# A change to a kernel

A Trainium2 kernel in Tile for eight cores. Each change is traced through the code before it is run; then its result is given, and at the end why.

## The inputs

From the reference program:

~~~python
D_MODEL = 1024
BATCH = 1
SEQ = 1024
DEPTH = 1
SSM_D_INNER = D_MODEL
SSM_HEAD_DIM = 64
SSM_HEADS = SSM_D_INNER // SSM_HEAD_DIM
SSM_GROUPS = 4
SSM_STATE = 128
SSM_CONV = 4
SSM_CHUNK = 128
SSM_CONV_DIM = SSM_D_INNER + 2 * SSM_GROUPS * SSM_STATE
ATT_D = D_MODEL
ATT_HEAD_DIM = 64
ATT_HEADS = ATT_D // ATT_HEAD_DIM
ATT_BLOCK = 128
RMS_EPS = 1e-6
IN_SPLITS = (SSM_D_INNER, SSM_CONV_DIM, SSM_HEADS, ATT_D, ATT_D, ATT_D, ATT_HEADS, ATT_D, D_MODEL, D_MODEL)
IN_COLS = SSM_D_INNER + SSM_CONV_DIM + SSM_HEADS + 4 * ATT_D + ATT_HEADS + 2 * D_MODEL
kernel_name = 'hybrid_ssd_fox_gated_merge'
_drawn_inputs = setup_float32
def setup_float32(seed: int = 0) -> dict:
    key = jax.random.key(0)
    ks = jax.random.split(key, 16)
    f32 = jnp.float32
    nl = DEPTH
    nrm = jax.random.normal
    x = nrm(ks[0], (BATCH, SEQ, D_MODEL), f32)
    pre_norm_g = 1.0 + 0.05 * nrm(ks[1], (nl, D_MODEL), f32)
    w_in = nrm(ks[2], (nl, D_MODEL, IN_COLS), f32) * D_MODEL ** -0.5
    conv_w = nrm(ks[3], (nl, SSM_CONV, SSM_CONV_DIM), f32) * SSM_CONV ** -0.5
    conv_b = 0.02 * nrm(ks[4], (nl, SSM_CONV_DIM), f32)
    dt0 = jnp.exp(jax.random.uniform(ks[5], (nl, SSM_HEADS), f32, minval=math.log(1e-3), maxval=math.log(1e-1)))
    dt_bias = dt0 + jnp.log(-jnp.expm1(-dt0))
    a_log = jnp.log(jax.random.uniform(ks[6], (nl, SSM_HEADS), f32, minval=1.0, maxval=16.0))
    d_skip = 1.0 + 0.1 * nrm(ks[7], (nl, SSM_HEADS), f32)
    ssm_norm_g = 1.0 + 0.05 * nrm(ks[8], (nl, SSM_D_INNER), f32)
    fgate_b = jax.random.uniform(ks[9], (nl, ATT_HEADS), f32, minval=1.0, maxval=4.0)
    w_branch_ssm = nrm(ks[10], (nl, SSM_D_INNER, D_MODEL), f32) * SSM_D_INNER ** -0.5
    w_branch_att = nrm(ks[11], (nl, ATT_D, D_MODEL), f32) * ATT_D ** -0.5
    w_out = nrm(ks[12], (nl, D_MODEL, D_MODEL), f32) * D_MODEL ** -0.5
    post_norm_g = 1.0 + 0.05 * nrm(ks[13], (nl, D_MODEL), f32)
    return {'x': x, 'pre_norm_g': pre_norm_g, 'w_in': w_in, 'conv_w': conv_w, 'conv_b': conv_b,
            'dt_bias': dt_bias, 'a_log': a_log, 'd_skip': d_skip, 'ssm_norm_g': ssm_norm_g,
            'fgate_b': fgate_b, 'w_branch_ssm': w_branch_ssm, 'w_branch_att': w_branch_att,
            'w_out': w_out, 'post_norm_g': post_norm_g}
def setup_float32(seed=0):
    import zlib
    import numpy as np
    out = dict(_drawn_inputs(seed))
    spreads = {}
    factors = {'conv_b': 2.977}
    for name, (base, spread) in spreads.items():
        noise = np.random.default_rng([zlib.crc32(name.encode()), seed]).standard_normal(out[name].shape)
        drawn = base * np.exp(spread * noise) if base else spread * noise
        out[name] = __import__('jax').numpy.asarray(drawn.astype(out[name].dtype))
    for name, factor in factors.items():
        out[name] = (out[name] * factor).astype(out[name].dtype)
    return out
def setup_inputs():
    return {k: jnp.asarray(v).astype(jnp.bfloat16) for k, v in setup_float32(0).items()}
~~~

## The kernel

This version passes the check below.

~~~python
import concourse.bass as bass
import concourse.tile as tile
from concourse import mybir
F32 = mybir.dt.float32
BF = mybir.dt.bfloat16
ACT = mybir.ActivationFunctionType
ALU = mybir.AluOpType
AX = mybir.AxisListType
T = 1024
KT = 8
EPS = 1e-6
O_Z, O_XS, O_B, O_C, O_DT = 0, 1024, 2048, 2560, 3072
O_Q, O_K, O_V, O_F, O_ZA, O_GS, O_GA = 3088, 4112, 5136, 6160, 6176, 7200, 8224
def input_shard_spec():
    c8 = ("core_a", "core_b", "hbm")
    return {
        "dt_bias": (None, c8),
        "a_log": (None, c8),
        "d_skip": (None, c8),
        "fgate_b": (None, c8),
    }
def kernel(tc: tile.TileContext, ins: dict, outs: list) -> None:
    nc = tc.nc
    x, w_in, out = ins["x"], ins["w_in"], outs[0]
    pid = nc.partition_id()
    grp = pid // 2
    groups = [list(range(8))]
    with (
        tc.sbuf_pool(name="sb", bufs=1) as sb,
        tc.psum_pool(name="ps", bufs=1) as ps,
    ):
        _n = [0]
        def S(shape, dt=BF, tag=None, bufs=1):
            _n[0] += 1
            return sb.tile(shape, dt, name=f"t{_n[0]}", tag=tag or f"t{_n[0]}", bufs=bufs)
        def P1(shape=(128, 512), dt=F32):
            _n[0] += 1
            return ps.tile(list(shape), dt, name=f"p{_n[0]}", tag="b1", bufs=2)
        def PM(shape=(128, 512), dt=F32):
            _n[0] += 1
            return ps.tile(list(shape), dt, name=f"p{_n[0]}", tag="mm", bufs=2)
        def P2(shape=(128, 1024), dt=F32):
            _n[0] += 1
            return ps.tile(list(shape), dt, name=f"p{_n[0]}", tag="b2", bufs=2)
        x2 = x[0]
        win = w_in[0]
        def load_cols(eng, off, n, idx, width=None, tag=None):
            t = S([128, KT, width or n], tag=tag)
            eng.dma_start(
                out=t[:, :, 0:n],
                in_=win[:, bass.ds(idx * n + off, n)].rearrange("(k p) c -> p k c", p=128),
            )
            return t
        xb = [S([128, 1024], BF, tag=f"pk{b}", bufs=2) for b in range(8)]
        for b in range(8):
            (nc.sync if b % 2 == 0 else nc.scalar).dma_start(out=xb[b][:], in_=x2[b * 128:(b + 1) * 128, :])
        ident = S([128, 128])
        nc.vector.memset(ident[:], 0.0)
        nc.gpsimd.affine_select(out=ident[:], in_=ident[:], compare_op=ALU.not_equal, fill=1.0, base=0, pattern=[[-1, 128]], channel_multiplier=1)
        pre_g = S([128, KT], F32)
        nc.gpsimd.dma_start(out=pre_g[:], in_=ins["pre_norm_g"][0].rearrange("(k p) -> p k", p=128))
        wv = load_cols(nc.sync, O_V, 128, pid, width=132)
        nc.gpsimd.dma_start(out=wv[:, :, 128:130], in_=win[:, bass.ds(pid * 2 + O_DT, 2)].rearrange("(k p) c -> p k c", p=128))
        nc.gpsimd.dma_start(out=wv[:, :, 130:132], in_=win[:, bass.ds(pid * 2 + O_F, 2)].rearrange("(k p) c -> p k c", p=128))
        hp = S([128, 6], F32)
        for i, nm_ in enumerate(("dt_bias", "fgate_b", "a_log")):
            nc.gpsimd.dma_start(out=hp[:, 2 * i:2 * i + 2], in_=ins[nm_][0:1, :].to_broadcast([128, 2]))
        w_q = load_cols(nc.sync, O_Q, 128, pid, tag="w_q")
        w_k = load_cols(nc.sync, O_K, 128, pid, tag="w_k")
        sm16 = S([128, 16])
        for i, (off, idx) in enumerate([(0, pid), (1024, grp), (1536, grp)]):
            nc.sync.dma_start(out=sm16[:, i * 4:i * 4 + 4], in_=ins["conv_w"][0][:, bass.ds(idx * 128 + off, 128)].rearrange("j c -> c j"))
            nc.sync.dma_start(out=sm16[:, 12 + i:13 + i], in_=ins["conv_b"][0][bass.ds(idx * 128 + off, 128)].unsqueeze(1))
        for h in range(2):
            nc.sync.dma_start(out=sm16[h * 64:(h + 1) * 64, 15:16], in_=ins["d_skip"][0:1, h:h + 1].to_broadcast([64, 1]))
        w_xs = load_cols(nc.sync, O_XS, 128, pid, tag="w_xs")
        w_B = load_cols(nc.sync, O_B, 128, grp, tag="w_B")
        w_C = load_cols(nc.sync, O_C, 128, grp, tag="w_C")
        w_z = load_cols(nc.sync, O_Z, 128, pid, tag="w_z")
        w_za = load_cols(nc.sync, O_ZA, 128, pid, tag="w_za")
        tri = S([128, 128])
        nc.vector.memset(tri[:], 0.0)
        nc.gpsimd.affine_select(out=tri[:], in_=tri[:], compare_op=ALU.is_gt, fill=1.0, base=0, pattern=[[-1, 128]], channel_multiplier=1)
        mask_qk = S([128, 128])
        nc.vector.memset(mask_qk[:], 0.0)
        nc.gpsimd.affine_select(out=mask_qk[:], in_=mask_qk[:], compare_op=ALU.is_ge, fill=-1e30, base=0, pattern=[[-1, 128]], channel_multiplier=1)
        mask_kq = S([128, 128])
        nc.vector.memset(mask_kq[:], 0.0)
        nc.gpsimd.affine_select(out=mask_kq[:], in_=mask_kq[:], compare_op=ALU.is_ge, fill=-1e30, base=0, pattern=[[1, 128]], channel_multiplier=-1)
        sng = S([128, KT], F32)
        nc.gpsimd.dma_start(out=sng[:], in_=ins["ssm_norm_g"][0].rearrange("(k p) -> p k", p=128))
        pg_b = S([128, 1024])
        nc.sync.dma_start(out=pg_b[:], in_=ins["post_norm_g"][0:1, :].to_broadcast([128, 1024]))
        w_g = S([128, KT, 2048])
        for k in range(0, KT, 2):
            nc.sync.dma_start(out=w_g[:, k:k + 2, :], in_=win[k * 128:(k + 2) * 128, O_GS:O_GS + 2048].rearrange("(k p) c -> p k c", p=128))
        w_bs = S([128, KT, 1024])
        w_ba = S([128, KT, 1024])
        for t, nm_ in ((w_bs, "w_branch_ssm"), (w_ba, "w_branch_att")):
            for k in range(0, KT, 4):
                nc.sync.dma_start(out=t[:, k:k + 4, :], in_=ins[nm_][0][k * 128:(k + 4) * 128, :].rearrange("(k p) c -> p k c", p=128))
        x_own = S([128, 1024])
        nc.sync.dma_start(out=x_own[:], in_=x2[bass.ds(pid * 128, 128), :])
        nhalf = S([128, 8], F32)
        nc.vector.memset(nhalf[:], -0.5)
        warm = S([128, 1], F32)
        nc.vector.memset(warm[:], 0.0)
        nc.scalar.activation(warm[:], warm[:], ACT.Exp)
        trif = S([128, 128], F32)
        nc.vector.tensor_copy(trif[:], tri[:])
        onesf = S([128, 128], F32)
        nc.vector.memset(onesf[:], 1.0)
        ones = S([128, 128])
        nc.vector.memset(ones[:], 1.0)
        vx = S([128, 8, 2, 65])
        nc.vector.memset(vx[:, :, :, 64], 1.0)
        lfp = S([128, 8, 2], F32)
        nc.vector.memset(lfp[:, 0, :], 0.0)
        QA = [S([128, T]) for _ in range(2)]
        KA = [S([128, T]) for _ in range(2)]
        for h in range(2):
            nc.vector.memset(QA[h][64:97, :], 0.0)
            nc.vector.memset(KA[h][64:97, :], 0.0)
            nc.vector.memset(QA[h][64:67, :], 1.0)
            nc.vector.memset(KA[h][96:97, :], 1.0)
        raws = [S([128, 3 + T]) for _ in range(3)]
        for r_ in raws:
            nc.vector.memset(r_[:, 0:3], 0.0)
        ys_r = S([128, 8, 128])
        ya_r = S([128, 8, 128])
        hT = S([128, KT, T], tag="hT")
        ssx = S([128, 8], F32)
        rsx = S([128, 8], F32)
        junk_a = S([128, 1024], tag="junk")
        junk_v = S([128, 1024], tag="yt")
        for b in range(8):
            if b % 2 == 0:
                nc.scalar.activation(junk_a[:], xb[b][:], ACT.Square, accum_out=ssx[:, b:b + 1])
            else:
                nc.vector.scalar_tensor_tensor(out=junk_v[:], in0=xb[b][:], scalar=1.0, in1=xb[b][:], op0=ALU.mult, op1=ALU.mult, accum_out=ssx[:, b:b + 1])
                sl = slice(b - 1, b + 1)
                nc.vector.tensor_scalar(out=rsx[:, sl], in0=ssx[:, sl], scalar1=1024.0 * EPS, scalar2=None, op0=ALU.add)
                nc.gpsimd.tensor_tensor(out=rsx[:, sl], in0=rsx[:, sl], in1=nhalf[:, 0:2], op=ALU.pow)
                for bb in (b - 1, b):
                    nc.vector.tensor_scalar(out=xb[bb][:], in0=xb[bb][:], scalar1=rsx[:, bb:bb + 1], scalar2=32.0, op0=ALU.mult, op1=ALU.mult)
        def transposes(half):
            for k in range(KT):
                pt = (P1 if k % 2 else PM)((128, 512), BF)
                for j in range(4):
                    nc.tensor.transpose(pt[:, j * 128:(j + 1) * 128], xb[half * 4 + j][:, k * 128:(k + 1) * 128], ident[:])
                dst = hT[:, k, half * 512:(half + 1) * 512]
                if k % 2 == 0:
                    nc.scalar.activation(dst, pt[:], ACT.Copy, scale=pre_g[:, k:k + 1])
                else:
                    nc.vector.tensor_scalar(out=dst, in0=pt[:], scalar1=pre_g[:, k:k + 1], scalar2=None, op0=ALU.mult)
        def proj(w, half):
            p = PM()
            for k in range(KT):
                nc.tensor.matmul(p[:], lhsT=w[:, k, :], rhs=hT[:, k, half * 512:(half + 1) * 512], start=(k == 0), stop=(k == KT - 1))
            return p
        u = S([128, 8, 4], F32)
        for half in range(2):
            transposes(half)
            for b in range(half * 4, half * 4 + 4):
                pv = PM()
                for k in range(KT):
                    nc.tensor.matmul(pv[:, 0:132], lhsT=hT[:, k, b * 128:(b + 1) * 128], rhs=wv[:, k, :], start=(k == 0), stop=(k == KT - 1))
                nc.vector.tensor_tensor(out=u[:, b, :], in0=pv[:, 128:132], in1=hp[:, 0:4], op=ALU.add)
                nc.scalar.copy(vx[:, b, :, 0:64], pv[:, 0:128].rearrange("p (h d) -> p h d", h=2))
            sl = slice(half * 512, (half + 1) * 512)
            p = proj(w_q, half)
            nc.scalar.activation(QA[0][0:64, sl], p[0:64, :], ACT.Copy, scale=0.125)
            nc.vector.tensor_scalar(out=QA[1][0:64, sl], in0=p[64:128, :], scalar1=0.125, scalar2=None, op0=ALU.mult)
            p = proj(w_k, half)
            nc.scalar.copy(KA[0][0:64, sl], p[0:64, :])
            nc.vector.tensor_copy(KA[1][0:64, sl], p[64:128, :])
        ua = S([128, 32], F32)
        uf = u[:].rearrange("p b c -> p (b c)")
        nc.scalar.activation(ua[:], uf, ACT.Abs)
        nc.scalar.activation(ua[:], ua[:], ACT.Exp, scale=-1.0)
        nc.scalar.activation(ua[:], ua[:], ACT.Ln, bias=1.0)
        aexp = S([128, 2], F32)
        nc.scalar.activation(aexp[:], hp[:, 4:6], ACT.Exp)
        ua3 = ua[:].rearrange("p (b c) -> p b c", c=4)
        dt = S([128, 8, 2], F32)
        lf = S([128, 8, 2], F32)
        nc.vector.scalar_tensor_tensor(out=lf[:], in0=u[:, :, 2:4], scalar=0.0, in1=ua3[:, :, 2:4], op0=ALU.min, op1=ALU.subtract)
        for b in range(1, 8):
            nc.vector.tensor_tensor(out=lfp[:, b, :], in0=lfp[:, b - 1, :], in1=lf[:, b - 1, :], op=ALU.add)
        nc.vector.scalar_tensor_tensor(out=dt[:], in0=u[:, :, 0:2], scalar=0.0, in1=ua3[:, :, 0:2], op0=ALU.max, op1=ALU.add)
        da = S([128, 8, 2], F32)
        for h in range(2):
            nc.vector.tensor_scalar(out=da[:, :, h], in0=dt[:, :, h], scalar1=aexp[:, h:h + 1], scalar2=-1.0, op0=ALU.mult, op1=ALU.mult)
        def split(src, n, parts):
            res, cur = [], src
            for i in range(parts):
                hi = S([128, n])
                nc.vector.tensor_copy(hi[:], cur)
                res.append(hi)
                if i + 1 < parts:
                    nxt = S([128, n], F32)
                    nc.vector.tensor_tensor(out=nxt[:], in0=cur, in1=hi[:], op=ALU.subtract)
                    cur = nxt[:]
            return res
        pf = P1()
        nc.tensor.matmul(pf[:, 0:16], lhsT=trif[:], rhs=lf[:].rearrange("p b h -> p (b h)"), start=True, stop=False)
        nc.tensor.matmul(pf[:, 0:16], lhsT=onesf[:], rhs=lfp[:].rearrange("p b h -> p (b h)"), start=False, stop=True)
        nf = S([128, 16], F32)
        nc.vector.tensor_scalar(out=nf[:], in0=pf[:, 0:16], scalar1=-1.0, scalar2=None, op0=ALU.mult)
        n3 = split(nf[:], 16, 3)
        nfs = S([128, 2, 8, 3])
        for i in range(3):
            nc.vector.tensor_copy(nfs[:, :, :, i], n3[i][:].rearrange("p (b h) -> p h b", h=2))
        for h in range(2):
            pr = P2()
            for b in range(8):
                nc.tensor.matmul(pr[64:67, b * 128:(b + 1) * 128], lhsT=nfs[:, h, b, :], rhs=ident[:], start=True, stop=True)
            nc.scalar.copy(KA[h][64:67, :], pr[64:67, :])
        sm = S([128, 16], F32)
        nc.vector.tensor_copy(sm[:], sm16[:])
        dg = S([128, 12, 128])
        for i in range(3):
            for j in range(4):
                nc.vector.tensor_scalar(out=dg[:, i * 4 + j, :], in0=ident[:], scalar1=sm[:, i * 4 + j:i * 4 + j + 1], scalar2=None, op0=ALU.mult)
        daf = da[:].rearrange("p b h -> p (b h)")
        dtf = dt[:].rearrange("p b h -> p (b h)")
        d2 = split(daf, 16, 2)
        pcs = P1()
        for i in range(2):
            nc.tensor.matmul(pcs[:, 0:16], lhsT=tri[:], rhs=d2[i][:], start=(i == 0), stop=(i == 1))
        cs = S([128, 16], F32)
        nc.vector.tensor_copy(cs[:], pcs[:, 0:16])
        seg = S([128, 2, T], F32, tag="seg")
        ecs = S([128, 2, T])
        te = S([128, 16], F32)
        dec = S([128, 16], F32)
        for h in range(2):
            for half in range(2):
                pb = P1()
                for c4 in range(4):
                    c = half * 4 + c4
                    for i in range(2):
                        nc.tensor.matmul(pb[:, c4 * 128:(c4 + 1) * 128], lhsT=d2[i][:, c * 2 + h:c * 2 + h + 1].to_broadcast([128, 128]), rhs=tri[:], start=(i == 0), stop=(i == 1))
                nc.scalar.activation(ecs[:, h, half * 512:(half + 1) * 512], pb[:], ACT.Exp)
                for c4 in range(4):
                    c = half * 4 + c4
                    j = c * 2 + h
                    nc.vector.tensor_scalar(out=seg[:, h, c * 128:(c + 1) * 128], in0=pb[:, c4 * 128:(c4 + 1) * 128], scalar1=cs[:, j:j + 1], scalar2=0.0, op0=ALU.subtract, op1=ALU.min)
                ends = pb[:].rearrange("p (c l) -> p c l", l=128)[:, :, 127]
                cs_v = cs[:].rearrange("p (c h) -> p h c", h=2)[:, h, half * 4:(half + 1) * 4]
                nc.vector.tensor_tensor(out=te[:].rearrange("p (c h) -> p h c", h=2)[:, h, half * 4:(half + 1) * 4], in0=ends, in1=cs_v, op=ALU.subtract)
                nc.vector.tensor_copy(dec[:].rearrange("p (c h) -> p h c", h=2)[:, h, half * 4:(half + 1) * 4], ends)
        nc.scalar.activation(te[:], te[:], ACT.Exp)
        nc.scalar.activation(dec[:], dec[:], ACT.Exp)
        decay = S([128, 2, T], tag="dcy")
        for h in range(2):
            nc.scalar.activation(decay[:, h, :], seg[:, h, :], ACT.Exp)
        w2 = S([128, 16], F32)
        nc.vector.tensor_tensor(out=w2[:], in0=te[:], in1=dtf, op=ALU.mult)
        szT = S([128, T])
        szaT = S([128, T])
        nm = [S([128, 8]) for _ in range(2)]
        def maxpass(h, qb):
            p = P2()
            w = (qb + 1) * 128
            for c0 in range(0, w, 512):
                c1 = min(w, c0 + 512)
                last = c1 == w
                nc.tensor.matmul(p[:, c0:c1], lhsT=QA[h][0:67, qb * 128:(qb + 1) * 128], rhs=KA[h][0:67, c0:c1], start=True, stop=not last)
                if last:
                    nc.tensor.matmul(p[:, qb * 128:w], lhsT=ident[:], rhs=mask_qk[:], start=False, stop=True)
            nc.vector.tensor_reduce(out=nm[h][:, qb:qb + 1], in_=p[:, 0:w], op=ALU.max, axis=AX.X, negate=True)
        conv = [S([128, T]) for _ in range(3)]
        for i, w in enumerate((w_xs, w_B, w_C)):
            for half in range(2):
                p = proj(w, half)
                nc.scalar.copy(raws[i][:, 3 + half * 512:3 + (half + 1) * 512], p[:])
                if i * 2 + half < 4:
                    maxpass(0, i * 4 + half * 2)
                    maxpass(0, i * 4 + half * 2 + 1)
            for half in range(2):
                pc = P1()
                for j in range(4):
                    nc.tensor.matmul(pc[:], lhsT=dg[:, i * 4 + j, :], rhs=raws[i][:, j + half * 512:j + half * 512 + 512], start=(j == 0), stop=(j == 3))
                nc.scalar.activation(conv[i][:, half * 512:(half + 1) * 512], pc[:], ACT.Silu, bias=sm[:, 12 + i:13 + i])
        xsT, BT, CT = conv
        def maxrow(h):
            pm = P2()
            for b in range(8):
                nc.tensor.matmul(pm[96:97, b * 128:(b + 1) * 128], lhsT=nm[h][:, b:b + 1], rhs=ident[:], start=True, stop=True)
            nc.vector.tensor_copy(QA[h][96:97, :], pm[96:97, :])
        ptx = P1((128, 1024), BF)
        for c in range(8):
            nc.tensor.transpose(ptx[:, c * 128:(c + 1) * 128], xsT[:, c * 128:(c + 1) * 128], ident[:])
        xdt = S([128, 16, 64], tag="w_xs")
        xde = S([128, 16, 64], tag="w_B")
        px3 = ptx[:].rearrange("p (c f) -> p c f", f=64)
        nc.vector.tensor_tensor(out=xde[:], in0=px3, in1=w2[:].unsqueeze(2).to_broadcast([128, 16, 64]), op=ALU.mult)
        nc.vector.tensor_tensor(out=xdt[:], in0=px3, in1=dtf.unsqueeze(2).to_broadcast([128, 16, 64]), op=ALU.mult)
        ptb = P1((128, 1024), BF)
        for c in range(8):
            nc.tensor.transpose(ptb[:, c * 128:(c + 1) * 128], BT[:, c * 128:(c + 1) * 128], ident[:])
        Bt = S([128, 1024], tag="w_C")
        nc.scalar.copy(Bt[:], ptb[:])
        G, CE = decay, ecs
        cbm = S([128, T], tag="w_q")
        for half in range(2):
            pcb = P1()
            for c4 in range(4):
                c = half * 4 + c4
                nc.tensor.matmul(pcb[:, c4 * 128:(c4 + 1) * 128], lhsT=BT[:, c * 128:(c + 1) * 128], rhs=CT[:, c * 128:(c + 1) * 128], start=True, stop=True)
            nc.vector.tensor_tensor(out=cbm[:, half * 512:(half + 1) * 512].rearrange("p (c l) -> p c l", l=128), in0=pcb[:].rearrange("p (c l) -> p c l", l=128), in1=tri[:].unsqueeze(1).to_broadcast([128, 4, 128]), op=ALU.mult)
        nc.gpsimd.tensor_tensor(out=CE[:, 1, :], in0=CT[:], in1=ecs[:, 1, :], op=ALU.mult)
        nc.vector.tensor_tensor(out=CE[:, 0, :], in0=CT[:], in1=ecs[:, 0, :], op=ALU.mult)
        psts = [P1(), P1()]
        for c in range(8):
            nc.tensor.matmul(psts[c // 4][:, (c % 4) * 128:(c % 4 + 1) * 128], lhsT=Bt[:, c * 128:(c + 1) * 128], rhs=xde[:, 2 * c:2 * c + 2, :].rearrange("p a b -> p (a b)"), start=True, stop=True)
        prevf = S([128, 8, 128], F32, tag="tg")
        prevb = S([128, 8, 128], tag="w_k")
        nc.vector.tensor_copy(prevf[:, 1, :], psts[0][:, 0:128])
        for c in range(2, 8):
            for h in range(2):
                hs = slice(h * 64, (h + 1) * 64)
                j = (c - 1) * 2 + h
                nc.vector.scalar_tensor_tensor(out=prevf[:, c, hs], in0=prevf[:, c - 1, hs], scalar=dec[:, j:j + 1], in1=psts[(c - 1) // 4][:, (c - 1) % 4 * 128 + h * 64:(c - 1) % 4 * 128 + (h + 1) * 64], op0=ALU.mult, op1=ALU.add)
        nc.vector.tensor_copy(prevb[:, 1:8, :], prevf[:, 1:8, :])
        for h in range(2):
            nc.vector.tensor_tensor(out=G[:, h, :], in0=cbm[:], in1=decay[:, h, :], op=ALU.mult)
        for w, o in ((w_z, szT), (w_za, szaT)):
            for half in range(2):
                p = proj(w, half)
                nc.scalar.activation(o[:, half * 512:(half + 1) * 512], p[:], ACT.Silu)
        yT = S([128, T], tag="w_z")
        for half in range(2):
            py = P1()
            for h in range(2):
                hs = slice(h * 64, (h + 1) * 64)
                for c4 in range(4):
                    c = half * 4 + c4
                    o = py[hs, c4 * 128:(c4 + 1) * 128]
                    nc.tensor.matmul(o, lhsT=xdt[:, 2 * c + h, :], rhs=G[:, h, c * 128:(c + 1) * 128], start=True, stop=(c == 0))
                    if c > 0:
                        nc.tensor.matmul(o, lhsT=prevb[:, c, hs], rhs=CE[:, h, c * 128:(c + 1) * 128], start=False, stop=True)
            sl = slice(half * 512, (half + 1) * 512)
            yt = S([128, 512], tag="yt")
            nc.vector.scalar_tensor_tensor(out=yt[:], in0=xsT[:, sl], scalar=sm[:, 15:16], in1=py[:], op0=ALU.mult, op1=ALU.add)
            nc.vector.tensor_tensor(out=yT[:, sl], in0=yt[:], in1=szT[:, sl], op=ALU.mult)
        with tc.collective(replica_groups=groups, shared_outs=[ys_r[:], ya_r[:]], sems=2) as cc:
            cc.remote_dma_broadcast_einops(ys_r[:], yT[:], remote_sem=cc.sems[0], rearrange="R p (S t) -> S p R t")
            cc.wait_inc(cc.sems[0], 16, acquire=[ys_r[:]])
            maxrow(0)
            for qb in range(8):
                maxpass(1, qb)
            maxrow(1)
            yaT = S([128, T], tag="w_za")
            oa = S([128, 8, 128])
            for h in range(2):
                Pk = []
                po = None
                for kb in range(9):
                    if kb < 8:
                        p = P2()
                        k0 = kb * 128
                        for c0 in range(0, T, 512):
                            a, c1 = max(k0, c0), c0 + 512
                            if a >= c1:
                                continue
                            first = a == k0
                            nc.tensor.matmul(p[:, a:c1], lhsT=KA[h][0:97, k0:k0 + 128], rhs=QA[h][0:97, a:c1], start=True, stop=not first)
                            if first:
                                nc.tensor.matmul(p[:, k0:k0 + 128], lhsT=ident[:], rhs=mask_kq[:], start=False, stop=True)
                        e = S([128, T], BF, tag=f"pk{kb}", bufs=2)
                        nc.scalar.activation(e[:, k0:T], p[:, k0:T], ACT.Exp)
                        Pk.append(e)
                    qb = kb - 1
                    if qb < 0:
                        continue
                    if qb % 4 == 0:
                        po = P1((128, 4, 65))
                    for j in range(qb + 1):
                        nc.tensor.matmul(po[:, qb % 4, :], lhsT=Pk[j][:, qb * 128:(qb + 1) * 128], rhs=vx[:, j, h, :], start=(j == 0), stop=(j == qb))
                    if qb % 4 == 3:
                        rec = S([128, 4], F32, tag="rec", bufs=2)
                        nc.vector.reciprocal(rec[:], po[:, :, 64])
                        nc.vector.tensor_tensor(out=oa[:, qb - 3:qb + 1, h * 64:(h + 1) * 64], in0=po[:, :, 0:64], in1=rec[:].unsqueeze(2).to_broadcast([128, 4, 64]), op=ALU.mult)
                        if h == 1:
                            sl = slice((qb - 3) * 128, (qb + 1) * 128)
                            pt = P1((128, 512), BF)
                            for j in range(4):
                                nc.tensor.transpose(pt[:, j * 128:(j + 1) * 128], oa[:, qb - 3 + j, :], ident[:])
                            nc.vector.tensor_tensor(out=yaT[:, sl], in0=pt[:], in1=szaT[:, sl], op=ALU.mult)
            cc.remote_dma_broadcast_einops(ya_r[:], yaT[:], remote_sem=cc.sems[1], rearrange="R p (S t) -> S p R t")
            cc.wait_inc(cc.sems[1], 16, acquire=[ya_r[:]])
            w_o = []
            for k in range(KT):
                w_o.append(S([128, 1024], BF, tag=f"pk{k}", bufs=2))
                nc.sync.dma_start(out=w_o[k][:], in_=ins["w_out"][0][k * 128:(k + 1) * 128, :])
            sq = S([128, 8, 128], tag="w_B")
            nc.vector.tensor_tensor(out=sq[:], in0=ys_r[:], in1=ys_r[:], op=ALU.mult)
            pss = PM()
            for g in range(4):
                for i in range(2):
                    nc.tensor.matmul(pss[:, g:g + 1], lhsT=sq[:, 2 * g + i, :], rhs=ones[:, 0:1], start=(i == 0), stop=(i == 1))
            rg4 = S([128, 4], F32)
            nc.vector.tensor_scalar(out=rg4[:], in0=pss[:, 0:4], scalar1=1.0 / 256, scalar2=EPS, op0=ALU.mult, op1=ALU.add)
            nc.gpsimd.tensor_tensor(out=rg4[:], in0=rg4[:], in1=nhalf[:, 0:4], op=ALU.pow)
            rdg = S([128, 4, 128], tag="yt")
            for g in range(4):
                nc.vector.tensor_scalar(out=rdg[:, g, :], in0=ident[:], scalar1=rg4[:, g:g + 1], scalar2=None, op0=ALU.mult)
            rg = PM()
            for g in range(4):
                nc.tensor.matmul(rg[:, g * 128:(g + 1) * 128], lhsT=ones[:], rhs=rdg[:, g, :], start=True, stop=True)
            yn = S([128, 8, 128], tag="w_C")
            for r in range(8):
                nc.vector.scalar_tensor_tensor(out=yn[:, r, :], in0=ys_r[:, r, :], scalar=sng[:, r:r + 1], in1=rg[:, (r // 2) * 128:(r // 2 + 1) * 128], op0=ALU.mult, op1=ALU.mult)
            hown = S([128, KT, 128], tag="w_xs")
            nc.vector.tensor_copy(hown[:], hT[:, :, bass.ds(pid * 128, 128)])
            tg = S([128, 16, 128], tag="tg")
            for q in range(4):
                p = PM()
                for j in range(4):
                    m = q * 4 + j
                    for k in range(KT):
                        nc.tensor.matmul(p[:, j * 128:(j + 1) * 128], lhsT=w_g[:, k, m * 128:(m + 1) * 128], rhs=hown[:, k, :], start=(k == 0), stop=(k == KT - 1))
                nc.scalar.activation(tg[:, q * 4:(q + 1) * 4, :], p[:].rearrange("p (a b) -> p a b", b=128), ACT.Tanh, scale=0.5)
        ms = S([128, 8, 128], tag="w_q")
        mT = S([128, 8, 128], tag="w_k")
        for bi, (wb, yr) in enumerate(((w_bs, yn), (w_ba, ya_r))):
            for half in range(2):
                p = PM()
                for j in range(4):
                    m = half * 4 + j
                    for k in range(KT):
                        nc.tensor.matmul(p[:, j * 128:(j + 1) * 128], lhsT=wb[:, k, m * 128:(m + 1) * 128], rhs=yr[:, k, :], start=(k == 0), stop=(k == KT - 1))
                sl = slice(half * 4, (half + 1) * 4)
                p3 = p[:].rearrange("p (a b) -> p a b", b=128)
                dst = ms if bi == 0 else mT
                nc.vector.scalar_tensor_tensor(out=dst[:, sl, :], in0=tg[:, bi * 8 + half * 4:bi * 8 + half * 4 + 4, :], scalar=1.0, in1=p3, op0=ALU.add, op1=ALU.mult)
                if bi == 1:
                    nc.vector.tensor_tensor(out=mT[:, sl, :], in0=mT[:, sl, :], in1=ms[:, sl, :], op=ALU.add)
        po2 = []
        ss2 = S([128, 2], F32)
        for half in range(2):
            p = P1()
            for k in range(KT):
                nc.tensor.matmul(p[:], lhsT=mT[:, k, :], rhs=w_o[k][:, half * 512:(half + 1) * 512], start=(k == 0), stop=(k == KT - 1))
            nc.scalar.activation(junk_a[:, half * 512:(half + 1) * 512], p[:], ACT.Square, accum_out=ss2[:, half:half + 1])
            po2.append(p)
        nc.vector.tensor_scalar(out=pg_b[:], in0=pg_b[:], scalar1=32.0, scalar2=None, op0=ALU.mult)
        rs = S([128, 1], F32)
        nc.vector.scalar_tensor_tensor(out=rs[:], in0=ss2[:, 0:1], scalar=4096.0 * EPS, in1=ss2[:, 1:2], op0=ALU.add, op1=ALU.add)
        nc.gpsimd.tensor_tensor(out=rs[:], in0=rs[:], in1=nhalf[:, 0:1], op=ALU.pow)
        of = S([128, 1024], tag="of")
        for half in range(2):
            sl = slice(half * 512, (half + 1) * 512)
            t = S([128, 512], BF, tag="rc")
            nc.vector.scalar_tensor_tensor(out=t[:], in0=po2[half][:], scalar=rs[:, 0:1], in1=pg_b[:, sl], op0=ALU.mult, op1=ALU.mult)
            nc.vector.tensor_tensor(out=of[:, sl], in0=t[:], in1=x_own[:, sl], op=ALU.add)
        o_r = S([128, 8, 1024], tag="hT")
        with tc.collective(replica_groups=groups, shared_outs=[o_r[:]], sems=1) as cc:
            cc.remote_dma_broadcast_einops(o_r[:], of[:], remote_sem=cc.sems[0], repeat="R p f -> S p R f")
            cc.wait_inc(cc.sems[0], 16, acquire=[o_r[:]])
        nc.sync.dma_start(out=out[0].rearrange("(r p) f -> p r f", p=128), in_=o_r[:])
~~~

## The check

Each version is built for the chip and then run in the instruction-level simulator with its race detector on. The run must end, and the outputs must be finite and agree with the reference within bounds. A version can fail by a data race, a semaphore race, a deadlock, NaN or inf, wrong values, a read of memory that it has not written, or a refusal by the build. The simulator fills memory that was never written with NaN and refuses most reads of bytes that still belong to an earlier tile. Tile gives a tile its slot at its first write; tiles of one tag take their slots in the order in which the code first writes them, while other ready work may be reordered; a deadlock over slots is found when the kernel is built. The race detector takes semaphore waits and drains, with what follows from them, as order. Queue order serves between TensorE's matmuls and transposes, except in the row-tile case below; on another engine it does not order a compute instruction's write after an earlier compute instruction's read, whatever the distance. It also counts as data races, when nothing orders them, two engines on one PSUM bank and 32-partition quadrant, reads included; two matmuls from different row tiles of one tiling mode into one bank and quadrant; and two Pool instructions in which different Q7 cores both read or both write the same 16 partitions, the cores being counted from each operand's start partition. A wait on an engine's compute instruction covers its earlier compute instructions. Most reads of SBUF or PSUM bytes last written under another tensor's name are refused, padding included.

## Change 1, to the kernel above

~~~diff
--- before.py
+++ after.py
@@ -1,6 +1,8 @@
 import concourse.bass as bass
 import concourse.tile as tile
 from concourse import mybir
+from concourse.libnrt import PhysicalAddress
+from concourse.replica_groups import get_dma_mask_from_physical, logical_to_physical_core_id
 F32 = mybir.dt.float32
 BF = mybir.dt.bfloat16
 ACT = mybir.ActivationFunctionType
@@ -94,7 +96,7 @@
         w_g = S([128, KT, 2048])
         for k in range(0, KT, 2):
             nc.sync.dma_start(out=w_g[:, k:k + 2, :], in_=win[k * 128:(k + 2) * 128, O_GS:O_GS + 2048].rearrange("(k p) c -> p k c", p=128))
-        w_bs = S([128, KT, 1024])
+        w_bs = S([128, KT, 1024], tag="w_bs")
         w_ba = S([128, KT, 1024])
         for t, nm_ in ((w_bs, "w_branch_ssm"), (w_ba, "w_branch_att")):
             for k in range(0, KT, 4):
@@ -450,14 +452,28 @@
         rs = S([128, 1], F32)
         nc.vector.scalar_tensor_tensor(out=rs[:], in0=ss2[:, 0:1], scalar=4096.0 * EPS, in1=ss2[:, 1:2], op0=ALU.add, op1=ALU.add)
         nc.gpsimd.tensor_tensor(out=rs[:], in0=rs[:], in1=nhalf[:, 0:1], op=ALU.pow)
-        of = S([128, 1024], tag="of")
+        of = [S([128, 512], tag=f"of{half}") for half in range(2)]
+        o_r = [S([128, 8, 512], tag=tag) for tag in ("hT", "w_bs")]
+        with tc.collective(replica_groups=groups, shared_outs=[o_r[0][:], o_r[1][:]], sems=2) as cc:
+            for half in range(2):
+                sl = slice(half * 512, (half + 1) * 512)
+                t = S([128, 512], BF, tag="rc")
+                nc.vector.scalar_tensor_tensor(out=t[:], in0=po2[half][:], scalar=rs[:, 0:1], in1=pg_b[:, sl], op0=ALU.mult, op1=ALU.mult)
+                nc.vector.tensor_tensor(out=of[half][:], in0=t[:], in1=x_own[:, sl], op=ALU.add)
+            for arm in tc.SwitchCoreId([mybir.EngineType.Pool]):
+                rank = arm.logical % 8
+                phys = logical_to_physical_core_id(arm.logical - rank, arm.node_id_4)
+                dst = PhysicalAddress.from_phys(phys, node_id=arm.node_id_4)
+                mask = get_dma_mask_from_physical(arm.pa.phys, phys)
+                for half in range(2):
+                    cc.remote_dma(o_r[half][:, rank, :], of[half][:], remote_sem=cc.sems[half], pid=dst.pnc, routing_id=dst.rid, dma_engine_mask=mask)
+                if rank == 0:
+                    arrivals = sum(
+                        bin(get_dma_mask_from_physical(logical_to_physical_core_id(arm.logical + r, arm.node_id_4), phys)).count("1")
+                        for r in range(8)
+                    )
+                    for half in range(2):
+                        cc.wait_inc(cc.sems[half], arrivals, acquire=[o_r[half][:]])
+        o2 = out[0].rearrange("(r p) f -> p r f", p=128)
         for half in range(2):
-            sl = slice(half * 512, (half + 1) * 512)
-            t = S([128, 512], BF, tag="rc")
-            nc.vector.scalar_tensor_tensor(out=t[:], in0=po2[half][:], scalar=rs[:, 0:1], in1=pg_b[:, sl], op0=ALU.mult, op1=ALU.mult)
-            nc.vector.tensor_tensor(out=of[:, sl], in0=t[:], in1=x_own[:, sl], op=ALU.add)
-        o_r = S([128, 8, 1024], tag="hT")
-        with tc.collective(replica_groups=groups, shared_outs=[o_r[:]], sems=1) as cc:
-            cc.remote_dma_broadcast_einops(o_r[:], of[:], remote_sem=cc.sems[0], repeat="R p f -> S p R f")
-            cc.wait_inc(cc.sems[0], 16, acquire=[o_r[:]])
-        nc.sync.dma_start(out=out[0].rearrange("(r p) f -> p r f", p=128), in_=o_r[:])
+            (nc.sync if half == 0 else nc.scalar).dma_start(out=o2[:, :, half * 512:(half + 1) * 512], in_=o_r[half][:])
~~~

### Trace

1. Hunks in order.
 - Imports: `PhysicalAddress`, `get_dma_mask_from_physical`, `logical_to_physical_core_id`.
 - `w_bs` gets the explicit tag "w_bs". Shape [128, 8, 1024] bf16 and bufs=1 are unchanged.
 - `of` becomes two [128, 512] bf16 tiles, tags of0 and of1.
 - `o_r` becomes two [128, 8, 512] bf16 tiles, in tags "hT" and "w_bs".
 - The last collective has two shared outputs and two semaphores. The arithmetic for `t` and `of` moves inside it. A `SwitchCoreId` on Pool replaces the broadcast with `remote_dma` to one core, and the wait sits under `if rank == 0`.
 - The output store becomes two DMAs, on sync and scalar, 512 columns each.

2. Space. The old `of` took 2048 bytes per partition; of0 and of1 take 1024 each. Each new `o_r` needs 8 * 512 * 2 = 8192 bytes. The "hT" slot is 8 * 1024 * 2 = 16384 bytes, and the "w_bs" slot is also 16384. Nothing grows, so this closes.

3. Do the reused slots still have readers? `hT` is last read by `nc.vector.tensor_copy(hown[:], hT[:, :, bass.ds(pid * 128, 128)])` on VectorE. `w_bs` is last read as `lhsT=wb[:, k, m * 128:(m + 1) * 128]` in the bi=0 trip. Each tag has bufs=1, so the new tile takes the slot only after the old tile's accessors. Locally, both readers feed `rs`: `hown` through `tg` to `ms`, and `w_bs` through `ms` to `mT`, `po2` and `ss2`. No cycle appears, since neither old tile is read after the collective opens.

4. Could a sender overwrite core 0's `w_bs` or `hT` while core 0 still reads them? Both tiles are listed: `shared_outs=[o_r[0][:], o_r[1][:]]`. The earlier form put `o_r` in tag "hT" through the same declaration. How peers learn that the buffer is free is inside the collective and is not printed. No printed line shows a receiver omitted from that declaration.

5. The arithmetic. For half=0, `t` = `po2[0]` * `rs` * `pg_b[:, 0:512]`, then `of[0]` = `t` + `x_own[:, 0:512]`. For half=1, columns 512:1024 go to `of[1][:]`. Each add writes all 512 columns of its tile. `t` has tag "rc", bufs=1: the second trip's write follows the first trip's add, also on VectorE, with Tile's dependency between them. PSUM is read by one operand only, `po2[half][:]`; the scalar `rs` and `pg_b` are in SBUF. Legal, and the values are the old ones.

6. PSUM. `po2` holds two P1 tiles in tag b1, bufs=2. No later P1 is allocated, and both banks stay live through step 5, where VectorE reads them. The ScalarE squares that read them precede `ss2`, and `rs` needs `ss2`, so the VectorE reads follow the ScalarE reads of the same bank. No bank conflict.

7. The sends. On a core with rank r, `phys = logical_to_physical_core_id(arm.logical - rank, ...)`. For rank 0 it names logical core 0; for rank 3, `3 - 3 = 0`; for rank 7, `7 - 7 = 0`. Every arm therefore has destination core 0 of the group. Core r writes `o_r[half][:, rank, :]`, which is [128, 512], from `of[half]`, also [128, 512]. On core 0 slots 0, 1, ..., 7 are each filled once per half. No two sends overlap, and the bytes are complete on core 0.

8. The count. `arrivals` is the sum over r=0..7 of the popcount of the mask from core r to core 0. Each sender uses `get_dma_mask_from_physical(arm.pa.phys, phys)`, the same function with the same pair. Does one engine in the mask give one increment? The Trainium skill's DMA page says that each participating engine posts a strongly ordered +1 after its data, and that for an ordinary DMA the full count is what means landed. The remote builder's own increment is not printed. The wait asks for the total of all senders on that semaphore, so a partial set cannot meet it. The old constant 16 was for `remote_dma_broadcast_einops`, a different call, and does not contradict a sum of masks. Each half has its own semaphore, so increments of half 1 cannot fill the count of half 0.

9. The removed block had an unconditional `cc.wait_inc(cc.sems[0], 16, acquire=[o_r[:]])` on every core, after a broadcast with `repeat="R p f -> S p R f"` that filled every core's `o_r`. The new wait is inside `if rank == 0:`. On cores 1 to 7 nothing increments the semaphores and nothing waits, so no hang arises from a missing arrival.

10. Who writes `o_r` on cores 1 to 7? The only lines that name `o_r` as a destination are the `remote_dma` calls, and step 7 shows all of them landing on core 0. There is no memset and no local copy. On core 1, neither `o_r[0]` nor `o_r[1]` receives a byte. Core 7 is the same.

11. Who reads `o_r` on those cores? The final loop stands outside both the switch and `if rank == 0`:
`(nc.sync if half == 0 else nc.scalar).dma_start(out=o2[:, :, half * 512:(half + 1) * 512], in_=o_r[half][:])`.
Every core runs it. On core 1 with half=0 it reads 8192 bytes per partition in the "hT" slot; if the new tile starts at the slot's base, these are the bytes of `hT[:, 0:4, :]`, written by ScalarE and VectorE under that tile's name. With half=1 it reads the slot whose bytes were loaded as `w_bs` by `nc.sync.dma_start(out=t[:, k:k + 4, :], ...)`. Both were last written under another tensor's name, and such a read is refused.

12. Could the declaration in `shared_outs` count as a write on every core? It names the buffers that peers may write; the data comes from the DMAs. The `acquire` is the printed line that ties a buffer to its arrival, and only rank 0 has it. No printed line gives the other seven cores an owner write. If the bytes were accepted anyway, those cores would store normalised inputs and branch weights into `out`, finite and wrong. It is not printed whether the comparison uses their copies.

13. The output DMAs on core 0. The halves write columns 0:512 and 512:1024 of the same rows, disjoint in DRAM, so two queues do not race. Both are HWDGE engines with SBUF source and DRAM destination, legal. Each has 128 partitions and 1024-byte runs: 8 runs per partition, 1024 in all, far below the descriptor limit.

14. Weighing. Core 0's path holds: complete slots, matched counts, separate semaphores. The fault is on cores 1 to 7, where an unconditional store reads two recycled tiles that no line fills, on every schedule. The stale read is met when the store runs, before any comparison of values. Forecast: the simulator refuses the read of `o_r` on a core other than rank 0. The remaining doubt is whether the unseen collective marks its shared outputs as written on all cores.

Verdict before the run: it reads memory that it has not written, or goes out of bounds (chance of passing: 20 in 100).

### Result

The version read memory that it had not written, or went out of bounds.

~~~text
concourse.bass_interp.WorkerFailure: Worker process crashed during simulation: 2 (exit code 1), 3 (exit code 1), 6 (exit code 1), 8 (exit code 1)
Worker 2 raised RuntimeError: Attempt to read data for sbuf tensor t246_1539 (id: 139) accessed memory that's potentially conflicting with
- t46_228 (line 37, id: 51)
(The other workers' errors are in this exception's `raised`, and on stderr.)
~~~

## Trying a fix

Step 11 found this fault. Counting the `S` calls makes t46_228 `hT`, so t246_1539, which shares its slot, is `o_r[0]`; worker 2 gives both names. The store therefore belongs under `if rank == 0:`, the only place where both halves arrive.

~~~diff
--- before.py
+++ after.py
@@ -475,5 +475,5 @@
                     for half in range(2):
                         cc.wait_inc(cc.sems[half], arrivals, acquire=[o_r[half][:]])
-        o2 = out[0].rearrange("(r p) f -> p r f", p=128)
-        for half in range(2):
-            (nc.sync if half == 0 else nc.scalar).dma_start(out=o2[:, :, half * 512:(half + 1) * 512], in_=o_r[half][:])
+                    o2 = out[0].rearrange("(r p) f -> p r f", p=128)
+                    for half in range(2):
+                        nc.gpsimd.dma_start(out=o2[:, :, half * 512:(half + 1) * 512], in_=o_r[half][:])
~~~

Only rank 0 now reads `o_r`, and each store inside the arm waits for that arm's count. The switch covers Pool alone, so the stores move to `nc.gpsimd`. No space or arrival count changes. The main risk is that cores 1 to 7 leave `out` unwritten, which fails if their copies are compared; a smaller one is the DMA inside a switch arm. Passing is somewhat more likely than not. Chance of passing: 66 in 100.

The patched version passed the check.

The run confirms that the refused read is gone and that this check passes although seven cores store nothing to `out`; it was not run on a chip. The patch cures the fault: those cores no longer read the unfilled tiles, in either slot. It gives up the split of the stores over `nc.sync` and `nc.scalar`, since both now go out from `nc.gpsimd`. Whether the move of engine was needed is not proven.

## Why change 1 failed

The check's rule decides the case: most reads of SBUF or PSUM bytes last written under another tensor's name are refused, and this store's read is one of them. Listing a tile in `shared_outs` fills nothing. The half-1 read, over `w_bs`, breaks the same rule by the code; no printed message names it.

The previous kernel was protected by its broadcast, which filled every core's `o_r`.

On a chip nothing printed would stop the read; those cores would store old activations and weights to `out`. Whether that harms the result depends on whether `out` is shared or compared per core, which is not printed; not run.

The trace in hindsight. Steps 10 and 11 decided it, and they hold. Step 9 is false in "On cores 1 to 7 nothing increments the semaphores and nothing waits". The join pads the other arms up to the largest count, and a dependent after the join waits for it; no hang follows either way. The message settles step 12's doubt for the tile in "hT": `shared_outs` does not count as a write on every core. Step 8 left the increment per engine open, and step 4 the peers' readiness; both rested on lines not printed. The patched version keeps those sends and counts, and it passed.

To carry over. When a broadcast becomes a gather to one core, check that every later read of the receive buffer is confined to that core, or that each other core which reads the buffer has first had the bytes that it reads written under the buffer's own name. A slot that an earlier tile used makes this no safer: its old bytes are refused too.
